# A change to a kernel

A Trainium2 kernel in Tile for eight cores. Each change is traced through the code before it is run; then its result is given, and at the end why.

## The inputs

From the reference program:

~~~python
D_MODEL = 2048
BATCH = 1
SEQ = 256
DEPTH = 1
MIX_WIDTH = D_MODEL
POOL_WIDTH = MIX_WIDTH // 2
RWKV_WIDTH = MIX_WIDTH - POOL_WIDTH
POOL_WINDOWS = (2, 4, 8, 16)
N_POOL_GROUPS = len(POOL_WINDOWS)
POOL_GROUP = POOL_WIDTH // N_POOL_GROUPS
HEAD_SIZE = 64
N_RWKV_HEADS = RWKV_WIDTH // HEAD_SIZE
D_DECAY_LORA = 64
D_AAA_LORA = 64
D_MV_LORA = 32
D_GATE_LORA = 160
D_FF = 4 * D_MODEL
D_PLE = 256
NORM_EPS = 1e-6
GN_EPS = 64e-5
SHIFT_WIDTH = 3 * RWKV_WIDTH + D_DECAY_LORA + D_AAA_LORA + D_GATE_LORA
IN_WIDTH = POOL_WIDTH + SHIFT_WIDTH
kernel_name = "hymba_pool_rwkv7_hybrid"
_drawn_inputs = setup_float32
def setup_float32(seed: int = 0) -> dict:
    key = jax.random.key(0)
    ks = iter(jax.random.split(key, 40))
    f32 = jnp.float32
    def nrm(shape, scale):
        return jax.random.normal(next(ks), shape, f32) * scale
    def unif(shape, lo, hi):
        return jax.random.uniform(next(ks), shape, f32, minval=lo, maxval=hi)
    L, Lm1, D, R = DEPTH, DEPTH - 1, D_MODEL, RWKV_WIDTH
    return {
        "x": nrm((BATCH, SEQ, D), 1.0),
        "p": nrm((DEPTH, BATCH, SEQ, D_PLE), 1.0),
        "attn_norm": 1.0 + nrm((L, D), 0.02),
        "w_in": nrm((L, D, IN_WIDTH), D ** -0.5),
        "mu_shift": unif((L, SHIFT_WIDTH), 0.0, 1.0),
        "w_vres_dn": nrm((Lm1, D, D_MV_LORA), D ** -0.5),
        "mu_vres": unif((Lm1, D_MV_LORA), 0.0, 1.0),
        "v0": nrm((Lm1, R), 0.5),
        "v_up": nrm((Lm1, D_MV_LORA, R), D_MV_LORA ** -0.5),
        "pool_w": nrm((L, N_POOL_GROUPS, POOL_GROUP, POOL_GROUP), POOL_GROUP ** -0.5),
        "pool_scale": 0.5 + nrm((L, POOL_WIDTH), 0.1),
        "w0": unif((L, R), -4.0, 1.0),
        "w_up": nrm((L, D_DECAY_LORA, R), D_DECAY_LORA ** -0.5),
        "a0": nrm((L, R), 0.3),
        "a_up": nrm((L, D_AAA_LORA, R), D_AAA_LORA ** -0.5),
        "g_up": nrm((L, D_GATE_LORA, R), D_GATE_LORA ** -0.5),
        "k_k": 0.85 + nrm((L, R), 0.05),
        "k_a": 1.0 + nrm((L, R), 0.05),
        "r_k": nrm((L, N_RWKV_HEADS, HEAD_SIZE), 0.1),
        "gn_g": 1.0 + nrm((L, R), 0.02),
        "gn_b": nrm((L, R), 0.02),
        "w_out": nrm((L, MIX_WIDTH, D), MIX_WIDTH ** -0.5),
        "mlp_norm": 1.0 + nrm((L, D), 0.02),
        "w_ffn_up": nrm((L, D, D_FF), D ** -0.5),
        "w_ffn_down": nrm((L, D_FF, D), D_FF ** -0.5),
        "ple_norm": 1.0 + nrm((L, D), 0.02),
        "w_ple_gate": nrm((L, D, D), D ** -0.5),
        "w_ple_proj": nrm((L, D_PLE, D), D_PLE ** -0.5),
        "final_norm": 1.0 + nrm((D,), 0.02),
    }
def setup_float32(seed=0):
    import zlib
    import numpy as np
    out = dict(_drawn_inputs(seed))
    spreads = {}
    factors = {'attn_norm': 3.654,
     'k_k': 47.686,
     'k_a': 2.773,
     'gn_g': 155.484,
     'gn_b': 165.842,
     'mlp_norm': 10.407,
     'ple_norm': 200.0,
     'final_norm': 20.332,
     'p': 8.0,
     'pool_scale': 6.216,
     'w_ple_gate': 8.0,
     'w_ple_proj': 8.0}
    for name, (base, spread) in spreads.items():
        noise = np.random.default_rng([zlib.crc32(name.encode()), seed]).standard_normal(out[name].shape)
        drawn = base * np.exp(spread * noise) if base else spread * noise
        out[name] = __import__('jax').numpy.asarray(drawn.astype(out[name].dtype))
    for name, factor in factors.items():
        out[name] = (out[name] * factor).astype(out[name].dtype)
    return out
def setup_inputs():
    return {k: jnp.asarray(v).astype(jnp.bfloat16) for k, v in setup_float32(0).items()}
~~~

## The kernel

This version passes the check below. Parts that the changes do not touch are left out, as marked.

~~~python
import math
import ml_dtypes
import numpy as np
import concourse.bass as bass
from concourse import mybir
ALL = ("core_a", "core_b", "hbm")
AF = mybir.ActivationFunctionType
OP = mybir.AluOpType
BF = mybir.dt.bfloat16
F32 = mybir.dt.float32
def input_shard_spec():
    spec = {
# ... lines 13 to 26 left out
def _masks():
    t = np.arange(64)
    row, col = t[:, None], t[None, :]
# ... lines 30 to 43 left out
def _const_pack():
    ms = _masks()
    ident = np.eye(128, dtype=np.float32)
# ... lines 47 to 67 left out
def kernel(tc, ins, outs):
# ... lines 69 to 71 left out
    with tc.sbuf_pool(name="sb", bufs=1) as sb, tc.psum_pool(name="pp", bufs=1) as pp:
        cnt = [0]
        def T(shape, dt=BF, name=None, tag=None):
            cnt[0] += 1
            if name is None and tuple(shape)[1:] == (256,) and dt == F32:
                return sb.tile(shape, dt, name=f"t{cnt[0]}", tag="tf", bufs=7)
            if name is None and tuple(shape) == (128, 4, 64) and dt == BF:
                return sb.tile(shape, dt, name=f"t{cnt[0]}", tag="m4", bufs=16)
            if name is None and tuple(shape) == (128, 4, 128) and dt == F32:
                return sb.tile(shape, dt, name=f"t{cnt[0]}", tag="rl", bufs=2)
            if tag is not None:
                return sb.tile(shape, dt, name=name, tag=tag, bufs=1)
            return sb.tile(shape, dt, name=name or f"t{cnt[0]}")
        def PS(dt=F32):
            cnt[0] += 1
            t = pp.tile([128, 512], F32, name=f"ps{cnt[0]}", tag="ps", bufs=7)
            return t[:] if dt == F32 else t[:].bitcast(BF)
        V, A, PE = nc.vector, nc.scalar, nc.tensor
# ... lines 90 to 96 stand in the diff
        xTv = xT[:].rearrange("p (h j r) t -> p h j (r t)", h=2, j=2)
        dall = [[xTv[:, h, j].rearrange("p (r t) -> p r t", r=8) for j in range(2)] for h in range(2)]
        x2w = T([128, 2, 16, 128], name="x2w")
        x2all = [[x2w[:, h, 8 * j:8 * j + 8, :] for j in range(2)] for h in range(2)]
        rall = T([128, 8, 1], F32, name="rall")
        sq2all = [T([128, 8, 1], F32, name=f"sq2all{h}") for h in range(2)]
        shared = [rall, lall, poolall, *rwall, *finall, sq1all, xT, x2w, *sq2all]
        with tc.collective(replica_groups=G8, shared_outs=[s[:] for s in shared], sems=20) as cc, tc.manual_schedule():
            semi = [0]
            def send(dst, src, pat="R p f -> S p R f", kind="repeat"):
                i = semi[0]
                semi[0] += 1
                inc = cc.remote_dma_broadcast_einops(dst, src, remote_sem=cc.sems[i], **{kind: pat})
                cc.wait_inc(cc.sems[i], inc, acquire=[dst])
# ... lines 111 to 113 left out
            GP = nc.gpsimd
            xs = T([128, 4, 2, 512], name="xs", tag="xs")
# ... lines 116 to 123 left out
            svA, svB, svC = (T([32, 128], name=f"sv{i}") for i in range(3))
            for t in (svA, svB, svC):
                GP.memset(t[:], 0.0)
            lw = T([36, 10, 128], name="lw")
# ... lines 128 to 167 left out
            wo = T([128, 16, 256], name="wo", tag="wo2")
# ... lines 169 to 185 left out
            ident = cst[:, 0:128]
# ... lines 187 to 190 left out
            ones = cst[:, 418:546]
            mk = {n: cst[:, 546 + 64 * i:610 + 64 * i] for i, n in enumerate(_MN)}
            def mb(n, k=2):
                return mk[n].unsqueeze(1).to_broadcast([128, k, 64])
# ... lines 195 to 197 left out
            def keepwarm(n):
                for _ in range(n):
                    PE.matmul(wps[:], lhsT=zer[:], rhs=zer[:].unsqueeze(1).to_broadcast([128, 4, 128]), start=True, stop=True)
# ... lines 201 to 208 left out
            halfs = T([128, 1], name="halfs")
            V.memset(halfs[:], 0.5)
            zcs = {}
# ... lines 212 to 214 left out
            def rsq(out, ssq, scale, eps, n, k=1):
                m = T([n, k], F32)
                V.tensor_scalar(m[:], ssq, scale, eps, OP.mult, OP.add)
                GP.tensor_tensor(out, m[:], nhalf[0:n, 0:k], OP.pow)
# ... lines 219 to 230 left out
            def zl_mm(q):
                for kt in range(4 * q, 4 * q + 4):
                    PE.matmul(zl_p[0:36, 0:256], lhsT=wl[:, kt, :], rhs=xT[:, kt, :], start=kt == 0, stop=kt == 15)
            rown = T([128, 1], F32, name="rown")
            for q in range(4):
                tp = PS(BF).rearrange("p (k t) -> p k t", k=4)
                for k in range(4):
                    for a in range(2):
                        PE.transpose(tp[:, k, a * 128:(a + 1) * 128], xs[:, q, a, k * 128:(k + 1) * 128], ident)
                if q == 1:
                    so_p = PS()
                    PE.matmul(so_p[:, 0:1], lhsT=blkf[:], rhs=sso[:], start=True, stop=True)
                    rsq(rown[:], so_p[:, 0:1], 1.0 / 2048, 1e-6, 128)
                    send(rall[:], rown[:])
                for k in range(4):
                    kt = q * 4 + k
                    if k < (4, 2, 2, 2)[q]:
                        V.tensor_scalar(xT[:, kt, :], tp[:, k, :], an[:, kt:kt + 1], None, OP.mult)
                    else:
                        A.activation(xT[:, kt, :], tp[:, k, :], AF.Copy, scale=an[:, kt:kt + 1])
                if q == 3:
                    V.tensor_copy(identf[:], ident)
# ... lines 253 to 263 stand in the diff
                return scs[id(sv)][0:p, o + j:o + j + 1]
            zl_s = T([36, 256], F32, name="zl_s")
            A.activation(zl_s[:], zl_p[0:36, 0:256], AF.Copy)
            rhs = T([128, 8, 32], F32, name="rhs")
            V.tensor_tensor(rhs[:], rall[:].to_broadcast([128, 8, 32]), tm.unsqueeze(1).to_broadcast([128, 8, 32]), OP.mult)
            keepwarm(1)
            rb_p = PS()
            PE.matmul(rb_p[:, 0:256], lhsT=onesf[:], rhs=rhs[:].rearrange("p r t -> p (r t)"), start=True, stop=True)
# ... lines 272 to 277 stand in the diff
            def shift(nm, zp, n, mucol, outs_, deng, rbv=None):
                zc = zcs[nm]
                V.tensor_tensor(zc[:, 1:257], zp[0:n, 0:256], rb[0:n, :] if rbv is None else rbv, OP.mult)
                df = T([n, 256], F32)
                deng.tensor_tensor(df[:], zc[:, 0:256], zc[:, 1:257], OP.subtract)
                for o in outs_:
                    V.scalar_tensor_tensor(o, df[:], mucol, zc[:, 1:257], OP.mult, OP.add)
            zl = T([36, 256], F32, name="zl")
            shift("l", zl_s, 36, col("mul", 0, 36), [zl[:]], V, rb_p[0:36, 0:256])
            tl = T([36, 256], F32)
            A.activation(tl[:], zl[:], AF.Tanh, scale=lco[:, 3:4])
# ... lines 289 to 291 left out
            V.scalar_tensor_tensor(ls[:], tl[:], lco[:, 2:3], al[:], OP.mult, OP.add)
            send(lall[:], ls[:])
# ... lines 294 to 309 left out
            pw = T([128, 2, 128], name="pw")
            SY.dma_start(out=pw[:], in_=ins["pool_w"][0, 0].rearrange("(k p) d -> p k d", p=128))
            pm_d = nc.inline_tensor(_pool_mats(), name="pm_d")
            pm = T([128, 2, 256], name="pm", tag="pm")
# ... lines 314 to 318 left out
            xo = T([128, 2, 256], name="xo", tag="xo")
            SY.dma_start(out=xo[:], in_=x[0, :, bass.ds(psy * 256, 256)].rearrange("(a p) c -> p a c", p=128))
            wod(2)
            wod(3)
            wj = T([128, 2, 256], name="wj")
            SY.dma_start(out=wj[:], in_=ins["w_ple_proj"][0].rearrange("(k p) c -> p k c", p=128))
            pt = T([128, 2, 256], name="pt")
            SY.dma_start(out=pt[:], in_=ins["p"][0, 0].rearrange("(a p) c -> p a c", p=128))
# ... lines 327 to 333 left out
            k_p = PS()
            zmm(ws["k"], 128, k_p)
            k_ = T([128, 256], F32, name="k_")
            shift("k", k_p, 128, col("muk"), [k_[:]], V)
            kks = T([128, 256], name="kks", tag="kks")
            A.activation(kks[:], k_[:], AF.Square, scale=col("kk"))
            kk0 = T([128, 256], F32)
# ... lines 341 to 347 stand in the diff
            ua_p = PS()
            lora([(0, 0), (1, 1)], ua_p, 0)
            lora([(2, 1), (3, 2), (4, 3)], ua_p, 256)
# ... lines 351 to 373 stand in the diff
            HS = (slice(0, 64), slice(64, 128))
            e5 = -0.5 * math.exp(-0.5)
            def F128(dt=F32):
                cnt[0] += 1
                return sb.tile([128, 128], dt, name=f"f{cnt[0]}", tag="f128", bufs=8)
            def M2(n=2, name=None, dt=BF):
# ... lines 380 to 383 left out
            def c2(ap):
                return ap.rearrange("p (c s) -> p c s", c=2)
            def PS3(n):
                return PS()[:, 0:64 * n].rearrange("p (c s) -> p c s", c=n)
            def mm4(out, lhsT, rhs, extra=()):
                for c in range(2):
                    for h in HS:
                        prs = [(lhsT, rhs), *extra]
                        for n, (l, r) in enumerate(prs):
                            PE.matmul(out(c)[h], lhsT=l(c)[h], rhs=r(c)[h], start=n == 0, stop=n == len(prs) - 1)
# ... lines 394 to 396 left out
            vz = []
# ... lines 398 to 404 left out
            zpt, dT = zdt[:, 0], zdt[:, 1]
# ... lines 406 to 417 left out
            def fill(n):
                for _ in range(n):
                    if nfill[0] < len(fillers):
                        fillers[nfill[0]]()
                        nfill[0] += 1
            wk = T([128, 8, 256], F32, name="wk", tag="xs")
            L, Ep, En, Ea, ta, km, r_, v_ = (wk[:, i, :] for i in range(8))
            at, rt, bt, kt_ = ([M2(2, f"{n}{h}") for h in range(2)] for n in ("at", "rt", "bt", "kt"))
            rtf, ktf, MrkT = ([M2(2, f"{n}{h}", F32) for h in range(2)] for n in ("rtf", "ktf", "MrkT"))
            A1, A1T, O32, O32T, O64, IM, IMT = ([None, None] for _ in range(7))
            MakT, MrbT, pa_, X, Z = ([None, None] for _ in range(5))
            Fs = T([128, 3], F32, name="Fs")
            F = T([128, 3], F32, name="F")
            L3 = L.rearrange("p (c s) -> p c s", c=4)
            tws = [F128(), F128()]
            for h in range(2):
                A.activation(tws[h][:], ua_p[:, 128 * h:128 * h + 128], AF.Tanh, bias=hw0[:], scale=0.5)
            for h in range(2):
                A.activation(ta[:, H2[h]], ua_p[:, 256 + 128 * h:384 + 128 * h], AF.Tanh, bias=ha0[:], scale=0.5)
            Lcs, lds = [F128(), F128()], [F128(), F128()]
            def ldecay(h):
# ... lines 439 to 496 stand in the diff
                A.activation(km1[:], ta[:, sl], AF.Identity, scale=hka[:], bias=omka[:])
                GP.tensor_tensor(km[:, sl], km1[:], k_[:, sl], OP.mult)
                GP.tensor_tensor(ktf[h][:], c2(km[:, sl]), c2(En[:, sl]), OP.mult)
                GP.tensor_copy(kt_[h][:], ktf[h][:])
                A.activation(Ep[:, sl], Lcs[h][:], AF.Exp)
            i64 = lambda c: mk["i64"]
            def pair(lx, rx, lz, rz, ex=None, ez=None, nf=0):
# ... lines 504 to 507 left out
                mm4(ch(pz), ch(lz), ch(rz), extra=[(i64, ch(ez))] if ez is not None else ())
                A.activation(Zo[:], pz, AF.Copy)
                fill(nf)
                return Xo, Zo
# ... lines 512 to 533 stand in the diff
            for h in range(2):
                pK = PS3(2)
                mm4(ch(pK), ch(kt_[h]), ch(at[h]))
                MakT[h] = M2()
# ... lines 538 to 553 stand in the diff
                tk_p = PS(BF)[:, 0:384].rearrange("p (m c s) -> p m c s", m=3, c=2)
                for m, src in enumerate((bt[h], kt_[h], at[h])):
                    for c in range(2):
                        for hh in HS:
                            PE.transpose(tk_p[hh, m, c, :], src[hh, c, :], ident[hh, hh])
                A.activation(vbk[h][:, 0:2], tk_p[:, 0:2], AF.Copy)
                A.activation(WA[h][:, :, 1, :], tk_p[:, 2], AF.Copy)
            T2, T1 = [None, None], [None, None]
            for h in range(2):
                T2[h], T1[h] = pair(O32T[h], X[h], O32[h], Z[h], nf=2)
            for h in range(2):
                vt_p = PS3(2)
                vh = c2(v_[:, H2[h]])
                for c in range(2):
                    for hh in HS:
                        PE.transpose(vt_p[hh, c, :], vh[hh, c, :], identf[hh, hh])
                V.tensor_copy(vtf[h][:], vt_p)
                A.activation(vbk[h][:, 2], vt_p, AF.Copy)
            Bt = [lambda c, h=h: vbk[h][:, 0, c, :] for h in range(2)]
            Kt = [lambda c, h=h: vbk[h][:, 1, c, :] for h in range(2)]
            Vt = [lambda c, h=h: vbk[h][:, 2, c, :] for h in range(2)]
            for h in range(2):
                X[h], Z[h] = pair(Z[h], T2[h], X[h], T1[h], X[h], Z[h], nf=1)
            for h in range(2):
# ... lines 578 to 583 stand in the diff
            T64, Z64 = [None, None], [None, None]
            for h in range(2):
                pT1 = PS3(2)
                mm4(ch(pT1), ch(O64[h]), ch(Z[h]))
# ... lines 588 to 593 stand in the diff
                mm4(lambda c: pR[:, 2 + c, :], ch(ktf[h]), ch(rtf[h]))
                MrbT[h] = M2()
                V.tensor_tensor(MrbT[h][:], pR[:, 0:2, :], mb("ui"), OP.mult)
                V.tensor_tensor(MrkT[h][:], pR[:, 2:4, :], mb("ui"), OP.mult)
            for h in range(2):
                pZ = PS3(2)
                mm4(ch(pZ), ch(X[h]), ch(T64[h]), extra=[(i64, ch(Z[h]))])
# ... lines 601 to 606 stand in the diff
            for h in range(2):
                pU = PS()[:, 0:256].rearrange("p (c x s) -> p c x s", c=2, x=2)
                mm4(lambda c: pU[:, c, :, :], ch(Z64[h]), lambda c: WA[h][:, c, :, :])
                Uv[h], Ua[h] = M2(), M2()
                V.tensor_copy(Ua[h][:], pU[:, :, 1, :])
                A.activation(Uv[h][:], pU[:, :, 0, :], AF.Copy)
                fill(2)
            for h in range(2):
# ... lines 615 to 618 left out
                V.tensor_tensor(PT[h][:], pP[:, 0:2, :], mb("i64"), OP.add)
                V.tensor_tensor(RT[h][:], pP[:, 2:4, :], rtf[h][:], OP.add)
                fill(1)
            mixs = [T([128, 128], name=f"mix{h}") for h in range(2)]
            mv = T([128, 4, 2], F32, name="mv")
# ... lines 624 to 630 stand in the diff
                s_p = PS()
                for hh in HS:
                    prs = [(Bt[h](i), Uv[h][:, i, :]), (Kt[h](i), Vt[h](i))] + ([(PT[h][:, i, :], S[:])] if S is not None else [])
# ... lines 634 to 640 stand in the diff
                S = Ss[c]
                y_p = PS()
                for hh in HS:
                    prs = [(MrkT[h][:, i, :], vtf[h][:, i, :]), (MrbT[h][:, i, :], Uv[h][:, i, :])] + ([(RT[h][:, i, :], S[:])] if S is not None else [])
                    for n, (l, r) in enumerate(prs):
                        PE.matmul(y_p[hh, 0:64], lhsT=l[hh], rhs=r[hh], start=n == 0, stop=n == len(prs) - 1)
                V.bn_stats(st[:, c, :], y_p[:, 0:64])
                V.bn_aggr(mv[:, c, :], st[:, c, :])
                ys.append(y_p)
            yns, rss = [None] * 2, [None] * 2
            def gn_rs(hf):
                rss[hf] = T([128, 2], F32, name=f"rs{hf}")
                rsq(rss[hf][:], mv[:, 2 * hf:2 * hf + 2, 1], 1.0, 64e-5, 128, 2)
            def mixout(hf):
# ... lines 655 to 657 left out
                yt_p = PS()
                for i in range(2):
                    V.tensor_scalar(yn[:, i, :], ys[c + i][:, 0:64], mv[:, c + i, 0:1], rs[:, i:i + 1], OP.subtract, OP.mult)
                    for hh in HS:
                        PE.transpose(yt_p[hh, i * 64:(i + 1) * 64], yn[hh, i, :], identf[hh, hh])
                my = F128()
# ... lines 664 to 704 stand in the diff
            for hf in range(2):
                tsl = slice(hf * 128, hf * 128 + 128)
                ops = []
                for j in range(2):
                    o_p = PS()
                    ops.append(o_p)
                    for R in range(8):
                        PE.matmul(o_p[:, 0:128], lhsT=wo[:, 8 + R, j * 128:(j + 1) * 128], rhs=rwall[hf][:, R, :], start=R == 0, stop=R == 7)
                    V.scalar_tensor_tensor(x1g[hf][:, j, :], o_p[:, 0:128], col("mn", j), xom[:, j, tsl], OP.mult, OP.add)
                send(x1all[hf], x1g[hf][:].rearrange("p j t -> p (j t)"))
                for j in range(2):
                    V.tensor_tensor(x1[:, j, tsl], ops[j][:, 0:128], xoT[:, j, tsl], OP.add)
                A.activation(sq1[:, :, tsl], x1[:, :, tsl], AF.Square)
            wd = T([128, 8, 2048], name="wd")
            GP.tensor_copy(wd[0:1, 0:1, 0:1], x1g[1][0:1, 1:2, 0:1])
            for cb in range(8):
                SY.dma_start(out=wd[:, :, cb * 256:cb * 256 + 256],
                             in_=ins["w_ffn_down"][0, :, cb * 256:cb * 256 + 256].rearrange("(k p) c -> p k c", p=128))
            wg = T([128, 16, 256], name="wg", tag="wp")
            for hf in range(4):
                SY.dma_start(out=wg[:, hf * 4:hf * 4 + 4, :], in_=ins["w_ple_gate"][0, hf * 512:(hf + 1) * 512, :].rearrange("(k p) c -> p k c", p=128))
            def ssq1_a():
                s1_p = PS()
                for j in range(2):
                    PE.matmul(s1_p[0:1, 0:256], lhsT=ones[:, 0:1], rhs=sq1[:, j, :], start=j == 0, stop=j == 1)
                s1 = T([1, 256], F32)
                A.activation(s1[:], s1_p[0:1, 0:256], AF.Copy)
                send(sq1all[:], s1[:], "R p f -> S (R p) f")
            r2b = T([128, 256], F32, name="r2b")
            def ssq1_b():
                s1b_p = PS()
# ... lines 736 to 741 stand in the diff
            hfs = []
            for hf in range(2):
                hT = hTw[:, hf]
                for f4 in range(2):
                    u_p = PS().rearrange("p (f t) -> p f t", f=4)
                    for f in range(4):
                        ft = f4 * 4 + f
                        for kt in range(16):
                            PE.matmul(u_p[:, f, :], lhsT=wu[:, kt, ft * 128:(ft + 1) * 128],
                                      rhs=x1all[hf][:, kt // 2, (kt % 2) * 128:(kt % 2) * 128 + 128], start=kt == 0, stop=kt == 15)
                    rl = T([128, 4, 128], F32)
                    A.activation(rl[:], u_p, AF.Relu)
                    V.tensor_tensor(hT[:, f4 * 4:f4 * 4 + 4, :], rl[:], rl[:], OP.mult)
                hfs.append(hT)
# ... lines 756 to 841 stand in the diff
~~~

## The check

Each version is built for the chip and then run in the instruction-level simulator with its race detector on. The run must end, and the outputs must be finite and agree with the reference within bounds. A version can fail by a data race, a semaphore race, a deadlock, NaN or inf, wrong values, a read of memory that it has not written, or a refusal by the build. The simulator fills memory that was never written with NaN and refuses most reads of bytes that still belong to an earlier tile. Tile gives a tile its slot at its first write; tiles of one tag take their slots in the order in which the code first writes them, while other ready work may be reordered; a deadlock over slots is found when the kernel is built.

## Change 1, to the kernel above

~~~diff
--- before.py
+++ after.py
@@ -90,7 +90,7 @@
         lall = T([36, 8, 256], name="lall")
         poolall = T([128, 8, 256], name="poolall")
         rwall = [T([128, 8, 128], name=f"rwall{h}") for h in range(2)]
-        finall = [T([128, 8, 257], name=f"finall{h}") for h in range(2)]
+        finall = [T([128, 8, 258], name=f"finall{h}") for h in range(2)]
         x1all = [f[:, :, 0:256] for f in finall]
         sq1all = T([8, 256], F32, name="sq1all")
         xT = T([128, 16, 256], name="xT")
@@ -253,11 +253,14 @@
             for q in range(4):
                 zl_mm(q)
             scs = {}
-            def unpack(sv, name):
+            def unpack(sv, name, act=False):
                 sv_p = PS(BF)
                 PE.transpose(sv_p[:, 0:32], sv[:], ident[0:32, 0:32])
                 sc = T([128, 32], F32, name=name)
-                V.tensor_copy(sc[:], sv_p[:, 0:32])
+                if act:
+                    A.activation(sc[:], sv_p[:, 0:32], AF.Copy)
+                else:
+                    V.tensor_copy(sc[:], sv_p[:, 0:32])
                 scs[id(sv)] = sc
             def col(n, j=0, p=128):
                 sv, o = rows[n]
@@ -272,6 +275,12 @@
             unpack(svA, "scA")
             rb = T([128, 256], F32, name="rb")
             A.activation(rb[:], rb_p[:, 0:256], AF.Copy)
+            unpack(svB, "scB", True)
+            hw0, ha0, hka, omka = (T([128, 1], F32) for _ in range(4))
+            GP.tensor_scalar(hw0[:], col("w0"), 0.5, None, OP.mult)
+            GP.tensor_scalar(ha0[:], col("a0"), 0.5, None, OP.mult)
+            GP.tensor_scalar(hka[:], col("ka"), 0.5, None, OP.mult)
+            GP.tensor_scalar(omka[:], col("ka"), -0.5, 1.0, OP.mult, OP.add)
             def zmm(wt, n, zp, kts=range(16)):
                 for kt in kts:
                     PE.matmul(zp[0:n, 0:256], lhsT=wt[:, kt, :], rhs=xT[:, kt, :], start=kt == 0, stop=kt == 15)
@@ -341,7 +350,8 @@
             V.tensor_scalar(kk0[:], k_[:], col("kk"), None, OP.mult)
             r_p = PS()
             zmm(ws["r"], 128, r_p)
-            unpack(svB, "scB")
+            zr = zcs["r"]
+            V.tensor_tensor(zr[:, 1:257], r_p[:, 0:256], rb[:], OP.mult)
             def lora(pairs, p, o):
                 for n, (i, r) in enumerate(pairs):
                     PE.matmul(p[:, o:o + 256], lhsT=lw[:, i, :], rhs=lall[:, r, :], start=n == 0, stop=n == len(pairs) - 1)
@@ -351,23 +361,10 @@
             kn_p = PS()
             for a in range(2):
                 PE.matmul(kn_p[:, 2 * a:2 * a + 2], lhsT=kks[:, a * 128:(a + 1) * 128], rhs=hsel, start=True, stop=True)
-            g_p = PS()
-            lora([(5, 3), (6, 4), (7, 5), (8, 6), (9, 7)], g_p, 0)
-            gb_p = PS()
-            for i in range(5, 10):
-                PE.matmul(gb_p[:, 0:1], lhsT=lw[:, i, :], rhs=halfs[0:36, :], start=i == 5, stop=i == 9)
-            keepwarm(2)
-            hw0, ha0, hka, omka = (T([128, 1], F32) for _ in range(4))
-            V.tensor_scalar(hw0[:], col("w0"), 0.5, None, OP.mult)
-            V.tensor_scalar(ha0[:], col("a0"), 0.5, None, OP.mult)
-            V.tensor_scalar(hka[:], col("ka"), 0.5, None, OP.mult)
-            V.tensor_scalar(omka[:], col("ka"), -0.5, 1.0, OP.mult, OP.add)
             knm = T([128, 4], F32, name="knm")
             V.tensor_scalar(knm[:], kn_p[:, 0:4], 1e-24, None, OP.max)
             rnt = T([128, 4], F32, name="rnt")
             GP.tensor_tensor(rnt[:], knm[:], nhalf[:], OP.pow)
-            zr = zcs["r"]
-            V.tensor_tensor(zr[:, 1:257], r_p[:, 0:256], rb[:], OP.mult)
             rdf = T([128, 256], F32)
             GP.tensor_tensor(rdf[:], zr[:, 0:256], zr[:, 1:257], OP.subtract)
             H2 = [slice(0, 128), slice(128, 256)]
@@ -439,58 +436,72 @@
                 sl = H2[h]
                 V.tensor_scalar(lds[h][:], tws[h][:], e5, e5, OP.mult, OP.add)
                 V.tensor_tensor_scan(L[:, sl], rmask[:, sl], lds[h][:], 0.0, OP.mult, OP.add)
-            def lexp(h):
-                sl = H2[h]
+            def lcen(h):
                 Lh = L3[:, 2 * h:2 * h + 2, :]
-                Lc, La = Lcs[h], F128()
-                V.scalar_tensor_tensor(c2(Lc[:]), Lh[:, :, 63:64].to_broadcast([128, 2, 64]), -0.5, Lh, OP.mult, OP.add)
-                A.activation(En[:, sl], Lc[:], AF.Exp, scale=-1.0)
-                V.tensor_tensor(La[:], Lc[:], lds[h][:], OP.subtract)
-                A.activation(Ea[:, sl], La[:], AF.Exp)
-            def lab(h):
-                sl = H2[h]
-                akk = F128()
-                V.scalar_tensor_tensor(akk[:], ta[:, sl], 1.0, kkn[:, sl], OP.add, OP.mult)
-                V.scalar_tensor_tensor(bt[h][:], c2(akk[:]), 0.5, c2(En[:, sl]), OP.mult, OP.mult)
-                V.scalar_tensor_tensor(at[h][:], c2(kkn[:, sl]), -1.0, c2(Ea[:, sl]), OP.mult, OP.mult)
+                V.scalar_tensor_tensor(c2(Lcs[h][:]), Lh[:, :, 63:64].to_broadcast([128, 2, 64]), -0.5, Lh, OP.mult, OP.add)
+                A.activation(En[:, H2[h]], Lcs[h][:], AF.Exp, scale=-1.0)
+            def lprev(h):
+                La = F128()
+                V.tensor_tensor(La[:], Lcs[h][:], lds[h][:], OP.subtract)
+                A.activation(Ea[:, H2[h]], La[:], AF.Exp)
             def mab_mm(h):
                 pA = PS3(4)
                 pa_[h] = pA
                 mm4(lambda c: pA[:, c, :], ch(at[h]), ch(bt[h]))
                 mm4(lambda c: pA[:, 2 + c, :], ch(bt[h]), ch(at[h]))
+            pas = [T([128, 4, 64], name=f"pas{h}") for h in range(2)]
             def mab_mask(h):
                 pA = pa_[h]
                 A1[h], A1T[h] = M2(), M2()
                 V.tensor_tensor(A1[h][:], pA[:, 0:2, :], mb("l16"), OP.mult)
                 V.tensor_tensor(A1T[h][:], pA[:, 2:4, :], mb("u16"), OP.mult)
+                A.activation(pas[h][:], pA, AF.Copy)
                 IM[h], IMT[h] = M2(), M2()
                 GP.tensor_tensor(IM[h][:], A1[h][:], mb("i64"), OP.add)
                 GP.tensor_tensor(IMT[h][:], A1T[h][:], mb("i64"), OP.add)
             ldecay(0)
-            lexp(0)
+            lcen(0)
+            ldecay(1)
+            lprev(0)
             rnx = T([128, 4, 64], name="rnx")
             V.tensor_copy(rnx[:], rnt[:].unsqueeze(2).to_broadcast([128, 4, 64]))
             rnx2 = rnx[:].rearrange("p x j -> p (x j)")
+            lcen(1)
+            lprev(1)
+            fill(8)
             rn_p = PS()
             for a in range(2):
                 PE.matmul(rn_p[:, a * 128:(a + 1) * 128], lhsT=rnx2[:, a * 128:(a + 1) * 128], rhs=ident, start=True, stop=True)
+            g_p = PS()
+            lora([(5, 3), (6, 4), (7, 5), (8, 6), (9, 7)], g_p, 0)
+            for i in range(5, 10):
+                PE.matmul(g_p[:, 256:257], lhsT=lw[:, i, :], rhs=halfs[0:36, :], start=i == 5, stop=i == 9)
             kkn = T([128, 256], F32, name="kkn")
-            for h in range(2):
+            akks = [F128(), F128()]
+            def lab_a(h):
                 V.tensor_tensor(kkn[:, H2[h]], kk0[:, H2[h]], rn_p[:, H2[h]], OP.mult)
-                if h == 0:
-                    lab(0)
-            fill(8)
+                V.scalar_tensor_tensor(akks[h][:], ta[:, H2[h]], 1.0, kkn[:, H2[h]], OP.add, OP.mult)
+            def lab_b(h):
+                V.scalar_tensor_tensor(bt[h][:], c2(akks[h][:]), 0.5, c2(En[:, H2[h]]), OP.mult, OP.mult)
+                V.scalar_tensor_tensor(at[h][:], c2(kkn[:, H2[h]]), -1.0, c2(Ea[:, H2[h]]), OP.mult, OP.mult)
+            lab_a(0)
+            lab_b(0)
+            fill(4)
             mab_mm(0)
-            ldecay(1)
+            fill(4)
+            lab_a(1)
             mab_mask(0)
-            lexp(1)
-            lab(1)
-            fill(4)
+            lab_b(1)
             mab_mm(1)
+            keepwarm(2)
+            mab_mask(1)
             for a in range(2):
                 V.scalar_tensor_tensor(warm[:, 0:128], identf[:], 1.0, rb[:, a * 128:(a + 1) * 128], OP.mult, OP.mult, accum_out=rstd[:, a:a + 1])
             V.scalar_tensor_tensor(r_, rdf[:], col("mur"), zr[:, 1:257], OP.mult, OP.add)
-            mab_mask(1)
+            unpack(svC, "scC", True)
+            gbias = T([128, 1], F32, name="gbias")
+            gs = T([128, 256], F32, name="gs")
+            G1 = T([128, 256], F32, name="G1")
             for h in range(2):
                 sl = H2[h]
                 km1 = F128()
@@ -512,22 +523,28 @@
             B2, B2T, B4, B4T, B8, B8T, P1, P1T, P2, P2T = ([None, None] for _ in range(10))
             for h in range(2):
                 B2[h], B2T[h] = pair(A1T[h], A1[h], A1[h], A1T[h], nf=2)
+            A.activation(gbias[:], g_p[:, 256:257], AF.Copy)
+            A.activation(gs[:], g_p[:, 0:256], AF.Identity, bias=gbias[:])
+            A.activation(G1[:], gs[:], AF.Copy, scale=col("gg"))
             for h in range(2):
                 O32[h], O32T[h] = M2(), M2()
-                V.tensor_tensor(O32[h][:], pa_[h][:, 0:2, :], mb("l32"), OP.mult)
-                V.tensor_tensor(O32T[h][:], pa_[h][:, 2:4, :], mb("u32"), OP.mult)
+                GP.tensor_tensor(O32[h][:], pas[h][:, 0:2, :], mb("l32"), OP.mult)
+                GP.tensor_tensor(O32T[h][:], pas[h][:, 2:4, :], mb("u32"), OP.mult)
+            shift("v", vz[0], 128, col("muv"), [v_], V)
             for h in range(2):
                 B4[h], B4T[h] = pair(B2T[h], B2[h], B2[h], B2T[h], nf=2)
                 P1[h], P1T[h] = pair(IMT[h], B2[h], IM[h], B2T[h], IM[h], IMT[h], nf=2)
             for h in range(2):
                 O64[h] = M2()
-                V.tensor_tensor(O64[h][:], pa_[h][:, 0:2, :], mb("l64"), OP.mult)
+                GP.tensor_tensor(O64[h][:], pas[h][:, 0:2, :], mb("l64"), OP.mult)
             for h in range(2):
                 V.tensor_tensor(rtf[h][:], c2(r_[:, H2[h]]), c2(Ep[:, H2[h]]), OP.mult)
                 GP.tensor_copy(rt[h][:], rtf[h][:])
             for h in range(2):
                 B8[h], B8T[h] = pair(B4T[h], B4[h], B4[h], B4T[h], nf=2)
                 P2[h], P2T[h] = pair(P1T[h], B4[h], P1[h], B4T[h], P1[h], P1T[h], nf=2)
+            br = T([128, 256], name="br", tag="kks")
+            V.scalar_tensor_tensor(br[:], r_, col("rk"), km, OP.mult, OP.mult)
             vbk = [T([128, 3, 2, 64], name=f"vbk{h}") for h in range(2)]
             vtf = [T([128, 2, 64], F32, name=f"vtf{h}") for h in range(2)]
             WA = [T([128, 2, 2, 64], name=f"WA{h}") for h in range(2)]
@@ -538,16 +555,6 @@
                 V.tensor_tensor(MakT[h][:], pK, mb("us"), OP.mult)
             for h in range(2):
                 X[h], Z[h] = pair(P2T[h], B8[h], P2[h], B8T[h], P2[h], P2T[h], nf=2)
-            shift("v", vz[0], 128, col("muv"), [v_], V)
-            unpack(svC, "scC")
-            gbias = T([128, 1], F32, name="gbias")
-            V.tensor_copy(gbias[:], gb_p[:, 0:1])
-            gs = T([128, 256], F32, name="gs")
-            A.activation(gs[:], g_p[:, 0:256], AF.Identity, bias=gbias[:])
-            G1 = T([128, 256], F32, name="G1")
-            A.activation(G1[:], gs[:], AF.Copy, scale=col("gg"))
-            br = T([128, 256], name="br", tag="kks")
-            V.scalar_tensor_tensor(br[:], r_, col("rk"), km, OP.mult, OP.mult)
             bo_p = PS()
             PE.matmul(bo_p[:, 0:256], lhsT=bones, rhs=br[:], start=True, stop=True)
             for h in range(2):
@@ -578,6 +585,12 @@
                 pW = PS3(2)
                 mm4(ch(pW), ch(MakT[h]), Vt[h])
                 A.activation(WA[h][:, :, 0, :], pW, AF.Copy)
+            fill(100)
+            for m in range(2):
+                d_p = PS()
+                for a in range(2):
+                    PE.matmul(d_p[:, 0:256], lhsT=zpt[:, a, m * 128:(m + 1) * 128], rhs=pm[:, a, :], start=a == 0, stop=a == 1)
+                A.activation(dT[:, m, :], d_p[:, 0:256], AF.Copy)
             A2 = T([128, 256], F32, name="A2")
             V.tensor_tensor(A2[:], bo_p[:, 0:256], v_, OP.mult)
             V.scalar_tensor_tensor(A2[:], A2[:], col("gb"), gs[:], OP.add, OP.mult)
@@ -588,6 +601,12 @@
                 T64[h] = M2()
                 V.tensor_copy(T64[h][:], pT1)
                 fill(1)
+            po_p = PS()
+            for m in range(2):
+                PE.matmul(po_p[:, 0:256], lhsT=pw[:, m, :], rhs=dT[:, m, :], start=m == 0, stop=m == 1)
+            po = T([128, 256], name="po")
+            A.activation(po[:], po_p[:, 0:256], AF.Copy, scale=col("psc"))
+            send(poolall[:], po[:])
             for h in range(2):
                 pR = PS3(4)
                 mm4(lambda c: pR[:, c, :], ch(bt[h]), ch(rt[h]))
@@ -601,6 +620,12 @@
                 Z64[h] = M2()
                 V.tensor_copy(Z64[h][:], pZ)
                 fill(1)
+            xoT = T([128, 2, 256], F32, name="xoT", tag="xoT")
+            xo_p = PS(BF).rearrange("p (j t) -> p j t", j=4)
+            for j in range(2):
+                for a in range(2):
+                    PE.transpose(xo_p[:, j, a * 128:(a + 1) * 128], xo[:, a, j * 128:(j + 1) * 128], ident)
+            A.activation(xoT[:], xo_p[:, 0:2, :], AF.Copy)
             V.tensor_tensor(Fs[:].unsqueeze(2), L3[:, 0:3, 63:64], L3[:, 1:4, 63:64], OP.add)
             A.activation(F[:], Fs[:], AF.Exp, scale=0.5)
             Uv, Ua, PT, RT = ([None, None] for _ in range(4))
@@ -624,7 +649,6 @@
             st = T([128, 4, 6], F32, name="st")
             Ss = [None]
             ys = []
-            xoT = T([128, 2, 256], F32, name="xoT", tag="xoT")
             def state(c):
                 h, i = c // 2, c % 2
                 S = Ss[-1]
@@ -634,7 +658,7 @@
                     for n, (l, r) in enumerate(prs):
                         PE.matmul(s_p[hh, 0:64], lhsT=l[hh], rhs=r[hh], start=n == 0, stop=n == len(prs) - 1)
                 Sn = T([128, 64], name=f"S{c}")
-                V.tensor_scalar(Sn[:], s_p[:, 0:64], F[:, c:c + 1], None, OP.mult)
+                A.activation(Sn[:], s_p[:, 0:64], AF.Copy, scale=F[:, c:c + 1])
                 Ss.append(Sn)
             def outp(c):
                 h, i = c // 2, c % 2
@@ -664,41 +688,27 @@
                 V.tensor_tensor(my[:], yt_p[:, 0:128], G1[:, H2[hf]], OP.mult)
                 V.tensor_tensor(mixs[hf][:], my[:], A2[:, H2[hf]], OP.add)
                 send(rwall[hf][:], mixs[hf][:])
-            fill(100)
+            xom = T([128, 2, 256], F32, name="xom", tag="pj")
+            def wpool(j):
+                o_p = PS()
+                for R in range(8):
+                    PE.matmul(o_p[:, 0:256], lhsT=wo[:, R, j * 128:(j + 1) * 128], rhs=poolall[:, R, :], start=R == 0, stop=R == 7)
+                V.tensor_tensor(xoT[:, j, :], xoT[:, j, :], o_p[:, 0:256], OP.add)
+                A.activation(xom[:, j, :], xoT[:, j, :], AF.Copy, scale=col("mn", j))
             state(0)
             outp(0)
             state(1)
             outp(1)
             gn_rs(0)
             state(2)
-            for m in range(2):
-                d_p = PS()
-                for a in range(2):
-                    PE.matmul(d_p[:, 0:256], lhsT=zpt[:, a, m * 128:(m + 1) * 128], rhs=pm[:, a, :], start=a == 0, stop=a == 1)
-                A.activation(dT[:, m, :], d_p[:, 0:256], AF.Copy)
+            outp(2)
+            wpool(0)
             mixout(0)
-            outp(2)
             outp(3)
             gn_rs(1)
-            po_p = PS()
-            for m in range(2):
-                PE.matmul(po_p[:, 0:256], lhsT=pw[:, m, :], rhs=dT[:, m, :], start=m == 0, stop=m == 1)
-            po = T([128, 256], name="po")
-            A.activation(po[:], po_p[:, 0:256], AF.Copy, scale=col("psc"))
-            send(poolall[:], po[:])
-            xo_p = PS(BF).rearrange("p (j t) -> p j t", j=4)
-            for j in range(2):
-                for a in range(2):
-                    PE.transpose(xo_p[:, j, a * 128:(a + 1) * 128], xo[:, a, j * 128:(j + 1) * 128], ident)
-            A.activation(xoT[:], xo_p[:, 0:2, :], AF.Copy)
+            wpool(1)
             mixout(1)
-            xom = T([128, 2, 256], F32, name="xom", tag="pj")
-            for j in range(2):
-                o_p = PS()
-                for R in range(8):
-                    PE.matmul(o_p[:, 0:256], lhsT=wo[:, R, j * 128:(j + 1) * 128], rhs=poolall[:, R, :], start=R == 0, stop=R == 7)
-                V.tensor_tensor(xoT[:, j, :], xoT[:, j, :], o_p[:, 0:256], OP.add)
-                V.tensor_scalar(xom[:, j, :], xoT[:, j, :], col("mn", j), None, OP.mult)
+            keepwarm(3)
             x1 = T([128, 2, 256], F32, name="x1")
             sq1 = T([128, 2, 256], name="sq1")
             x1g = [T([128, 2, 128], name=f"x1g{h}") for h in range(2)]
@@ -736,6 +746,24 @@
                 PE.matmul(s1b_p[:, 0:256], lhsT=onesf[0:8, :], rhs=sq1all[:], start=True, stop=True)
                 V.tensor_scalar(r2b[:], s1b_p[:, 0:256], 1.0 / 2048, 1e-6, OP.mult, OP.add)
                 V.reciprocal(r2b[:], r2b[:])
+            pT_p = PS(BF).rearrange("p (j t) -> p j t", j=4)
+            for j in range(2):
+                for a in range(2):
+                    PE.transpose(pT_p[:, j, a * 128:(a + 1) * 128], pt[:, a, j * 128:(j + 1) * 128], ident)
+            pT = T([128, 2, 256], name="pT", tag="pm")
+            A.activation(pT[:], pT_p[:, 0:2, :], AF.Copy)
+            keepwarm(2)
+            pj = T([128, 2, 256], F32, name="pj", tag="pj")
+            for a in range(2):
+                pj_p = PS()
+                for j in range(2):
+                    PE.matmul(pj_p[:, 0:256], lhsT=pT[:, j, a * 128:(a + 1) * 128], rhs=wj[:, j, :], start=j == 0, stop=j == 1)
+                A.activation(pj[:, a, :], pj_p[:, 0:256], AF.Copy, scale=0.5)
+            keepwarm(2)
+            tw = T([128, 8, 256], F32, name="tw", tag="xs")
+            x1pn, x2 = tw[:, 0:2, :], tw[:, 2:4, :]
+            for j in range(2):
+                GP.tensor_scalar(x1pn[:, j, :], x1[:, j, :], col("pn", j), None, OP.mult)
             dsw = T([128, 2, 2, 8, 128], name="dsw", tag="wo2")
             dsend = [[dsw[:, h, j] for j in range(2)] for h in range(2)]
             hTw = T([128, 2, 8, 128], name="hTw", tag="wv")
@@ -756,86 +784,106 @@
                 if hf == 0:
                     ssq1_a()
             ssq1_b()
-            for hf in range(2):
+            def down(hf, j, d0, n):
                 hT = hfs[hf]
-                for j in range(2):
-                    for d4 in range(2):
-                        dn_p = PS().rearrange("p (f t) -> p f t", f=4)
-                        for dd in range(4):
-                            mt = (d4 * 4 + dd) * 2 + j
-                            for ft in range(8):
-                                PE.matmul(dn_p[:, dd, :], lhsT=wd[:, ft, mt * 128:(mt + 1) * 128], rhs=hT[:, ft, :], start=ft == 0, stop=ft == 7)
-                        if d4 == 0:
-                            V.tensor_copy(dsend[hf][j][:, 0:4, :], dn_p)
-                        else:
-                            A.activation(dsend[hf][j][:, 4:8, :], dn_p, AF.Copy)
-                    send(dall[hf][j], dsend[hf][j], "R p S f -> S p R f", "rearrange")
-            pT_p = PS(BF).rearrange("p (j t) -> p j t", j=4)
-            for j in range(2):
-                for a in range(2):
-                    PE.transpose(pT_p[:, j, a * 128:(a + 1) * 128], pt[:, a, j * 128:(j + 1) * 128], ident)
-            pT = T([128, 2, 256], name="pT", tag="pm")
-            A.activation(pT[:], pT_p[:, 0:2, :], AF.Copy)
-            pj = T([128, 2, 256], F32, name="pj", tag="pj")
-            for a in range(2):
-                pj_p = PS()
-                for j in range(2):
-                    PE.matmul(pj_p[:, 0:256], lhsT=pT[:, j, a * 128:(a + 1) * 128], rhs=wj[:, j, :], start=j == 0, stop=j == 1)
-                A.activation(pj[:, a, :], pj_p[:, 0:256], AF.Copy, scale=0.5)
-            x2 = T([128, 2, 256], F32, name="x2", tag="xoT")
-            for hf in range(2):
+                dn_p = PS().rearrange("p (f t) -> p f t", f=4)
+                for dd in range(n):
+                    mt = (d0 + dd) * 2 + j
+                    for ft in range(8):
+                        PE.matmul(dn_p[:, dd, :], lhsT=wd[:, ft, mt * 128:(mt + 1) * 128], rhs=hT[:, ft, :], start=ft == 0, stop=ft == 7)
+                V.tensor_tensor(dsend[hf][j][:, d0:d0 + n, :], dn_p[:, 0:n, :],
+                                r2b[:, hf * 128:hf * 128 + 128].unsqueeze(1).to_broadcast([128, n, 128]), OP.mult)
+            def a2a(hf, j):
+                send(dall[hf][j], dsend[hf][j], "R p S f -> S p R f", "rearrange")
+            sq2 = tw[:, 6, :].bitcast(BF).rearrange("p (h j t) -> p h j t", h=2, j=2)
+            def x2sum(hf, j):
                 tsl = slice(hf * 128, hf * 128 + 128)
-                sq2 = T([128, 2, 128])
-                for j in range(2):
-                    r_p = PS()
-                    for R in range(8):
-                        PE.matmul(r_p[:, 0:128], lhsT=ident, rhs=dall[hf][j][:, R, :], start=R == 0, stop=R == 7)
-                    V.tensor_tensor(x2[:, j, tsl], r_p[:, 0:128], r2b[:, tsl], OP.mult)
-                    V.tensor_tensor(x2[:, j, tsl], x2[:, j, tsl], x1[:, j, tsl], OP.add)
-                    x2g = T([128, 128])
-                    V.tensor_scalar(x2g[:], x2[:, j, tsl], col("pn", j), None, OP.mult)
-                    send(x2all[hf][j], x2g[:])
-                    A.activation(sq2[:, j, :], x2[:, j, tsl], AF.Square)
+                r_p = PS()
+                for R in range(8):
+                    PE.matmul(r_p[:, 0:128], lhsT=ident, rhs=dall[hf][j][:, R, :], start=R == 0, stop=R == 7)
+                x2g = T([128, 128])
+                V.scalar_tensor_tensor(x2g[:], r_p[:, 0:128], col("pn", j), x1pn[:, j, tsl], OP.mult, OP.add)
+                send(x2all[hf][j], x2g[:])
+                V.tensor_tensor(x2[:, j, tsl], r_p[:, 0:128], x1[:, j, tsl], OP.add)
+                A.activation(sq2[:, hf, j, :], x2[:, j, tsl], AF.Square)
+            xts = [None, None]
+            pjx = tw[:, 4:6, :]
+            def s2mm(hf):
+                tsl = slice(hf * 128, hf * 128 + 128)
                 s2_p = PS()
                 for j in range(2):
-                    PE.matmul(s2_p[:, 0:1], lhsT=sq2[:, j, :], rhs=ones[:, 0:1], start=j == 0, stop=j == 1)
+                    PE.matmul(s2_p[:, 0:1], lhsT=sq2[:, hf, j, :], rhs=ones[:, 0:1], start=j == 0, stop=j == 1)
                 s2 = T([128, 1], F32)
                 V.tensor_copy(s2[:], s2_p[:, 0:1])
                 send(sq2all[hf][:], s2[:])
-            fins = []
-            for hf in range(2):
-                tsl = slice(hf * 128, hf * 128 + 128)
                 xt_p = PS()
                 for j in range(2):
                     PE.matmul(xt_p[:, j * 128:(j + 1) * 128], lhsT=x2[:, j, tsl], rhs=identf[:], is_transpose=True, start=True, stop=True)
+                V.tensor_tensor(pjx[:, hf, :], xt_p[:, 0:256], pj[:, hf, :], OP.add)
+            hr2 = [None, None]
+            gts = [None, None]
+            def gate_r(hf):
                 s2s = T([128, 1], F32)
                 V.tensor_reduce(s2s[:], sq2all[hf][:].rearrange("p r f -> p (r f)"), mybir.AxisListType.X, OP.add)
-                r2 = T([128, 1], F32)
-                rsq(r2[:], s2s[:], 1.0 / 2048, 1e-6, 128)
-                hr2 = T([128, 1], F32)
-                V.tensor_scalar(hr2[:], r2[:], 0.5, None, OP.mult)
-                gt_p = PS()
-                for j in range(2):
-                    for R in range(8):
-                        PE.matmul(gt_p[:, 0:256], lhsT=x2all[hf][j][:, R, :], rhs=wg[:, 2 * R + j, :], start=j == 0 and R == 0, stop=j == 1 and R == 7)
-                tg = T([128, 256], F32)
-                A.activation(tg[:], gt_p[:, 0:256], AF.Tanh, scale=hr2[:])
+                hr2[hf] = T([128, 1], F32, name=f"hr2{hf}")
+                rsq(hr2[hf][:], s2s[:], 4.0 / 2048, 4e-6, 128)
+            def gate_mm(hf, j):
+                if j == 0:
+                    gts[hf] = PS()
+                for R in range(8):
+                    PE.matmul(gts[hf][:, 0:256], lhsT=x2all[hf][j][:, R, :], rhs=wg[:, 2 * R + j, :], start=j == 0 and R == 0, stop=j == 1 and R == 7)
+            tgs = [None, None]
+            def gate_t(hf):
+                tgs[hf] = T([128, 256], F32)
+                A.activation(tgs[hf][:], gts[hf][:, 0:256], AF.Tanh, scale=hr2[hf][:])
+            def final_x(hf):
                 x3 = T([128, 256], F32)
-                V.scalar_tensor_tensor(x3[:], tg[:], 1.0, pj[:, hf, :], OP.add, OP.mult)
-                V.tensor_tensor(x3[:], x3[:], xt_p[:, 0:256], OP.add)
-                fin = T([128, 257], name=f"fin{hf}")
+                V.tensor_tensor(x3[:], tgs[hf][:], pj[:, hf, :], OP.mult)
+                V.tensor_tensor(x3[:], x3[:], pjx[:, hf, :], OP.add)
+                fin = T([128, 258], name=f"fin{hf}")
                 jk = T([128, 256])
-                s3p = T([128, 1], F32)
-                A.activation(jk[:], x3[:], AF.Square, accum_out=s3p[:])
-                V.tensor_copy(fin[:, 256:257], s3p[:])
+                A.activation(jk[:], x3[:], AF.Square, accum_out=fin[:, 256:258].bitcast(F32))
                 V.tensor_tensor(fin[:, 0:256], x3[:], fnb[:], OP.mult)
                 send(finall[hf][:], fin[:])
             obw = T([128, 2, 8, 256], name="obw", tag="wo2")
-            for hf in range(2):
+            def final_o(hf):
                 s3 = T([128, 1], F32)
-                V.tensor_reduce(s3[:], finall[hf][:, :, 256:257].rearrange("p r f -> p (r f)"), mybir.AxisListType.X, OP.add)
+                V.tensor_reduce(s3[:], finall[hf][:, :, 256:258].bitcast(F32).rearrange("p r f -> p (r f)"), mybir.AxisListType.X, OP.add)
                 r3 = T([128, 1], F32)
                 rsq(r3[:], s3[:], 1.0 / 2048, 1e-6, 128)
                 ob = obw[:, hf]
-                V.tensor_scalar(ob, finall[hf][:, :, 0:256], r3[:], None, OP.mult)
-                nc.sync.dma_start(out=outs[0][0, hf * 128:(hf + 1) * 128, :], in_=ob.rearrange("p r f -> p (r f)"))
+                for q, eng in ((0, nc.sync), (1, nc.scalar)):
+                    V.tensor_scalar(ob[:, 4 * q:4 * q + 4], finall[hf][:, 4 * q:4 * q + 4, 0:256], r3[:], None, OP.mult)
+                    eng.dma_start(out=outs[0][0, hf * 128:(hf + 1) * 128, q * 1024:q * 1024 + 1024], in_=ob[:, 4 * q:4 * q + 4].rearrange("p r f -> p (r f)"))
+            down(0, 0, 0, 4)
+            down(0, 0, 4, 4)
+            a2a(0, 0)
+            down(0, 1, 0, 4)
+            down(0, 1, 4, 4)
+            a2a(0, 1)
+            down(1, 0, 0, 4)
+            x2sum(0, 0)
+            down(1, 0, 4, 4)
+            a2a(1, 0)
+            x2sum(0, 1)
+            down(1, 1, 0, 4)
+            s2mm(0)
+            down(1, 1, 4, 2)
+            down(1, 1, 6, 2)
+            a2a(1, 1)
+            gate_r(0)
+            gate_mm(0, 0)
+            gate_mm(0, 1)
+            gate_t(0)
+            x2sum(1, 0)
+            x2sum(1, 1)
+            s2mm(1)
+            final_x(0)
+            gate_mm(1, 0)
+            gate_r(1)
+            keepwarm(2)
+            gate_mm(1, 1)
+            gate_t(1)
+            final_x(1)
+            final_o(0)
+            final_o(1)
~~~

### Trace

1. The diff, in order.
 - `finall` rows grow from 257 to 258.
 - `unpack` gains a ScalarE copy. `unpack(svB)` moves up, and `hw0`, `ha0`, `hka`, `omka` move up, on GpSimd.
 - `zr` is written early. `g_p` takes column 256 in place of `gb_p`.
 - `lexp` and `lab` split into `lcen`, `lprev`, `lab_a`, `lab_b` (tag `f128`). `pas` copies `pA`, and the `O32`, `O32T`, `O64` masks go to GpSimd.
 - `unpack(svC)`, `gs`, `G1`, the v shift and `br` move up, as do the pool product, its send and `xoT`.
 - `Sn` goes to ScalarE. `wpool` replaces the old output half.
 - `pT` and `pj` move before the FFN. `tw` (tag `xs`) holds `x1pn`, `x2`, `pjx`, `sq2`.
 - `r2b` is applied before the exchange. The tail is functions called in an interleaved order, with the sum of squares as fp32 in columns 256:258.

2. Is the fp32 in `finall` aligned? Row r starts at byte 516r, and column 256 adds 512. For r=0, 3, 7 that gives 512, 2060, 4124, all multiples of 4. `fin[:, 256:258].bitcast(F32)` is `[128, 1]`. ACT's `accum_out` writes all four bytes and `fin[:, 0:256]` the rest before the send. The receiver reads `[128, 8, 1]` with a step of 129 floats. The accumulator is fp32, so its precision is not lowered.

3. `finall` is also `x1all`. Can a peer overwrite it while this core's up projection reads it? A peer's fin(0) needs its `sq2all[0]` and `x2all[0]`, so it needs this core's `send(x2all[0][j], x2g[:])`. That follows the `r_p` matmuls, which PE issues after every up matmul. The Trainium skill's TensorE page states that matmuls start and complete in program order, so the reads are over. Half 1 has the same chain through x2sum(1, j).

4. `dall` aliases `xT`. The last `xT` reads are in the fillers, finished by `fill(100)` before the state stage. A peer's first a2a needs both of this core's x1 sends, which depend on later PE work.

5. Sends: rall, lall, poolall, two rwall, two x1, sq1, four dall, four x2, two sq2, two fin: 20, against `sems=20`. Each takes a fresh index, and every core traces one order. For a2a(1,1) the wait needs only peers' down(1,1), which depends on nothing later. No semaphore is reused and no cycle appears.

6. `g_p`: five matmuls fill columns 0:256, then i=5 with `start=True` hits column 256. Does that spoil the first group? It clears written-bits of the whole bank but leaves the data, as the Trainium skill's PSUM page states. Nothing accumulates into 0:256 afterwards, and i=6..9 add to column 256.

7. `mab_mask`: VectorE reads `pA` twice and ScalarE copies it into `pas`, all in one bank. Different engines on one bank within a tensor are serialized by the dependency tracking, so these reads cannot collide. GpSimd reads only `A1`, `A1T`, `pas` and the mask constants, all SBUF. `pA` is released right after the copy, earlier than before.

8. PSUM slots, 7. Around `mab_mm(1)`: `g_p`, `pA1`, `pA0` until its mask, `rn_p` until `lab_a(1)`, `vz[0]`, and possibly one filler tile, so at most 6 live. The old order held `gb_p` and both `pA` much longer. State stage: three y tiles, `o_p`, `yt_p`: 5, then mixout(0) frees two. Tail: `gts[0]` or `gts[1]` plus `r_p`, `s2_p`, `xt_p`. None waits on a later reader.

9. Tag `f128`, 8 slots, by first write: tws0, tws1, lds0, Lcs0, lds1, La0, Lcs1, La1, akks0, akks1, km1. When akks0 is written, Lcs0 and Lcs1 remain, and tws, lds, La have all had their last reads. With km1 the live set is about five. Tag `tf` has 7: `kk0` until `lab_a(1)`, `rdf` until `r_`, one v `df`; later `tgs` and `x3`. No overflow.

10. Is everything in the v shift ready? `vz[0]` is now read after 8 + 4 + 4 + 2·2 = 20 fillers, where 36 ran before. The filler bodies are left out. If v's 16 k-steps are one filler each and come first, 20 covers them, but the printed lines cannot settle it. Likewise `unpack(svB)` needs its rows loaded by then; those DMAs are in left-out lines too. A load traced after the unpack would give zeros.

11. Scalars: `col("gg")`, `col("rk")`, `col("psc")`, `col("gb")` all come after `unpack(svC)`. `col("w0")`, `col("a0")` and `col("ka")` come after both earlier unpacks. `d_p` reads `zpt` after `fill(100)`, and `po` follows.

12. Slots reused: `tw` takes `wk`'s place. Its first write is `x1pn` after x1 is complete, and `v_`, `r_`, `km`, `En` are all read earlier. `tw` is 8 × 1024 bytes, as `wk`. The `sq2` bitcast is 512 bf16 = 2·2·128. `xom` and `pj` share a tag, with xom's last read in the x1 loop before pj. `pT` follows `pm`'s last read. `obw` follows `dsw`, and its first write waits for the a2a sources to be read.

13. Space: `pas` adds 2 × 512 bytes and the two old `sq2` tiles of 512 bytes go. `finall` goes from 4112 to 4128 bytes, within one 32-byte rounding. Small scalars shrink. Growth is nil.

14. Arithmetic. `r2b` is the same per token on every core, so scaling each partial before the sum is equal up to bf16 rounding. x2g = r_p·pn + x1·pn. hr2 = (4m + 4e-6)^-0.5 = half the old r2. x3 = tg·pj + (xt + pj), equal to (tg + 1)·pj + xt. `xom` scales `xoT` after the pool term is added in `wpool`, as before. `outp(2)` needs `Ss[2]` from state(1), and `outp(3)` needs state(2).

15. Operands: each new VectorE line has at most one PSUM tensor (`dn_p`, `r_p`, `xt_p`, `o_p`). GpSimd's `x1pn` reads SBUF `x1` and an SBUF scalar. ScalarE takes `F[:, c:c + 1]` as an fp32 scale. The second output DMA is issued from ACT, on disjoint columns.

16. Weighing: no certain fault was met. The riskiest printed access is a peer's `finall` write over `x1all`, closed by the x2g dependence on `r_p`. The remaining doubt is the 20-filler count before the v shift and the earlier svB unpack. The forecast is a pass.

Verdict before the run: it passes the check (chance of passing: 80 in 100).

### Result

The version produced NaN or inf.

~~~text
concourse.bass_interp.WorkerFailure: Worker process crashed during simulation: 1 (exit code 1), 4 (exit code 1), 5 (exit code 1)
Worker 1 raised bass_rust.NonfiniteError: fin0_2025 has 1 nan elements, 0.0030281007751937986%
(The other workers' errors are in this exception's `raised`, and on stderr.)
~~~

## Trying a fix

Workers 1, 4 and 5 crashed; only worker 1's error is printed. One element of `fin0_2025` is 0.0030281 % of 128 · 258 = 33024, so the whole `fin` tile was read, which `send(finall[hf][:], fin[:])` does as bf16. `accum_out=fin[:, 256:258].bitcast(F32)` put one fp32 sum across two bf16 columns. Its low 16 bits are arbitrary mantissa bits; 254 of 65536 patterns are a bf16 NaN, about four among 8 · 128 sums of a half. Step 2 checked alignment only. A repair can send finite bf16 values and keep the sum's precision: the rounded sum in column 256 and its remainder in column 257, added in fp32 by the receiver. One bf16 column would lose the precision gained. The other new bitcast, `sq2`, is written and read as bf16 only.

~~~diff
--- before.py
+++ after.py
@@ -843,5 +843,8 @@
                 fin = T([128, 258], name=f"fin{hf}")
                 jk = T([128, 256])
-                A.activation(jk[:], x3[:], AF.Square, accum_out=fin[:, 256:258].bitcast(F32))
+                s3p = T([128, 1], F32)
+                A.activation(jk[:], x3[:], AF.Square, accum_out=s3p[:])
+                V.tensor_copy(fin[:, 256:257], s3p[:])
+                V.tensor_tensor(fin[:, 257:258], s3p[:], fin[:, 256:257], OP.subtract)
                 V.tensor_tensor(fin[:, 0:256], x3[:], fnb[:], OP.mult)
                 send(finall[hf][:], fin[:])
@@ -849,5 +852,7 @@
             def final_o(hf):
                 s3 = T([128, 1], F32)
-                V.tensor_reduce(s3[:], finall[hf][:, :, 256:258].bitcast(F32).rearrange("p r f -> p (r f)"), mybir.AxisListType.X, OP.add)
+                s8 = T([128, 8, 1], F32)
+                V.tensor_tensor(s8[:], finall[hf][:, :, 256:257], finall[hf][:, :, 257:258], OP.add)
+                V.tensor_reduce(s3[:], s8[:].rearrange("p r f -> p (r f)"), mybir.AxisListType.X, OP.add)
                 r3 = T([128, 1], F32)
                 rsq(r3[:], s3[:], 1.0 / 2048, 1e-6, 128)
~~~

Every column of `fin` then holds an ordinary bf16 number: a positive sum and a remainder of at most about 2^-8 of it. Their fp32 sum nearly restores the original. The width stays 258, and no send or PSUM slot is added. The four new tiles take 128 bytes per partition, which the removed small tiles should cover. What may remain is a race or wrong value that the early stop hid; a pass is likelier. Chance of passing: 84 in 100.

The patched version was refused by the build.

~~~text
(Matmult: I-927)Source Kernel "test_kernel:timed_kernel"File "kernel.py",line 576 [INTERNAL_ERROR] [NCC_IBIR151] PSUM partition on transpose matrix multiplication outputs must be 0, got partition 64 instead! - Please open a support ticket at https:/issues/new. You may also be able to obtain more information using the 'XLA_IR_DEBUG' and 'XLA_HLO_DEBUG' environment variables.
~~~

### A second try, on top of the first

The run ended in the build, so it does not show how the first patch simulates; neither it nor change 1 touches the named line. Counted through the hunk headers, line 576 is `PE.transpose(vt_p[hh, c, :], vh[hh, c, :], identf[hh, hh])`. With `hh = slice(64, 128)` its output starts at PSUM partition 64, and the compiler accepts only 0 for a transpose. The starting version prints the same line and passed, so what in the new version makes the rule bite is not settled by the printed lines. A repair can bring the upper half without a transpose there. A plain matmul by the identity gives `in.T`, and `mm4` already writes both halves that way. `yt_p` and `tk_p` have the same form. For `tk_p` the output becomes fp32, 384 of the 512 columns.

~~~diff
--- before.py
+++ after.py
@@ -559,9 +559,9 @@
             PE.matmul(bo_p[:, 0:256], lhsT=bones, rhs=br[:], start=True, stop=True)
             for h in range(2):
-                tk_p = PS(BF)[:, 0:384].rearrange("p (m c s) -> p m c s", m=3, c=2)
+                tk_p = PS()[:, 0:384].rearrange("p (m c s) -> p m c s", m=3, c=2)
                 for m, src in enumerate((bt[h], kt_[h], at[h])):
                     for c in range(2):
                         for hh in HS:
-                            PE.transpose(tk_p[hh, m, c, :], src[hh, c, :], ident[hh, hh])
+                            PE.matmul(tk_p[hh, m, c, :], lhsT=src[hh, c, :], rhs=ident[hh, hh], start=True, stop=True)
                 A.activation(vbk[h][:, 0:2], tk_p[:, 0:2], AF.Copy)
                 A.activation(WA[h][:, :, 1, :], tk_p[:, 2], AF.Copy)
@@ -574,5 +574,5 @@
                 for c in range(2):
                     for hh in HS:
-                        PE.transpose(vt_p[hh, c, :], vh[hh, c, :], identf[hh, hh])
+                        PE.matmul(vt_p[hh, c, :], lhsT=vh[hh, c, :], rhs=identf[hh, hh], start=True, stop=True)
                 V.tensor_copy(vtf[h][:], vt_p)
                 A.activation(vbk[h][:, 2], vt_p, AF.Copy)
@@ -684,5 +684,5 @@
                     V.tensor_scalar(yn[:, i, :], ys[c + i][:, 0:64], mv[:, c + i, 0:1], rs[:, i:i + 1], OP.subtract, OP.mult)
                     for hh in HS:
-                        PE.transpose(yt_p[hh, i * 64:(i + 1) * 64], yn[hh, i, :], identf[hh, hh])
+                        PE.matmul(yt_p[hh, i * 64:(i + 1) * 64], lhsT=yn[hh, i, :], rhs=identf[hh, hh], start=True, stop=True)
                 my = F128()
                 V.tensor_tensor(my[:], yt_p[:, 0:128], G1[:, H2[hf]], OP.mult)
~~~

No printed transpose then writes at partition 64, and the matmuls have the operand forms of `mm4`. Each product is with the identity, so the values stay; `start=True` clears only written-bits, and nothing accumulates in these tiles afterwards. Slots and SBUF are unchanged. The risks are a transpose of this form in a left-out line, the unexplained acceptance of the starting version, and a fault of the first patch that the refusal hid. Chance of passing: 66 in 100.

The patched version passed the check.

The run confirms both patches together; it was not run on a chip. The first removes the NaN that the simulator reported: column 256 holds the rounded sum and column 257 its remainder. It quiets the check and mends no fault that a chip would meet, since the sent bytes already held the fp32 sum. The first try's "Step 2 checked alignment only" is false: that step also checked which bytes are written and the accumulator's precision. It gives up the direct accumulator write and adds three VectorE instructions per half. "the compiler accepts only 0 for a transpose" is false as a general rule: the starting version passed with the same three transposes. Why the build refused `vt_p` stays open, and no run separates the three replacements.

## Why change 1 failed

The deciding rule comes from the message: its element count is that of the whole tile as bf16, so finiteness was judged in the dtype of the view that was read, here bf16 because that read takes no bitcast, and not in the fp32 view. The access that triggered it is not named; it is likely the bf16 read by the send.

Before the change the sum went to its own fp32 tile `s3p`, and `V.tensor_copy(fin[:, 256:257], s3p[:])` converted it, so no raw half-word entered the bf16 tile. The fp32 sum itself was likely finite, and the repair mends no wrong arithmetic.

Of the refusal, the run bears out only that with plain matmuls by the identity in those three places the build accepts the kernel.

On a chip (not run) the send moves bf16 to bf16 without a cast and the receiver reads the four bytes back as fp32, so only the checker objects.

The trace in hindsight. Step 2 went wrong. It checked alignment, byte coverage and the accumulator's precision, and stopped. It assumed that bytes written as fp32 stay harmless while a bf16 view passes through `send(finall[hf][:], fin[:])`. The printed tile dtype and the rule that a version fails by NaN or inf were enough to ask what the two columns hold as bf16: one of them gets the sum's low half, arbitrary bits, in 128 rows, two halves and eight cores.

Step 16 repeated the miss by ranking the `finall` overwrite as the riskiest access. Its other doubt, the 20 fillers before the v shift and the early `unpack(svB, "scB", True)`, was no fault: the patched version keeps both and passes. The recounts in steps 5 and 10 hold.

Step 12's other bitcast, `tw[:, 6, :].bitcast(BF)`, also stays in the patched version.

To carry over. When a change stores fp32 bits in a bf16 tile through `bitcast`, check every later access that uses the tile's declared dtype, a send included, because a half-word of a finite sum can be a bf16 NaN to the simulator.
